# A change to a kernel

A Trainium2 kernel in Tile for eight cores. Each change is traced through the code before it is run; then its result is given, and at the end why.

## The inputs

From the reference program:

~~~python
D_MODEL = 1024
BATCH = 1
SEQ = 256
DEPTH = 2
N_MIXERS = 2
N_HEADS = 16
HEAD_DIM = D_MODEL // N_HEADS
MOBA_BLOCK = 256
MOBA_TOPK = 3
Q_CHUNK = 64
CONV_WIDTH = 31
D_FF = 2816
N_SUB = 3
N_ATTN = (DEPTH + 1) // 2
N_CONV = DEPTH // 2
EPS = 1e-6
kernel_name = "moba_conformer_conv_hybrid_adaln"
_drawn_inputs = setup_float32
def setup_float32(seed: int = 0) -> dict:
    key = jax.random.key(0)
    ks = jax.random.split(key, 24)
    D = D_MODEL
    nrm = lambda k, shape, fan_in: jax.random.normal(k, shape, jnp.float32) * (fan_in ** -0.5)
    small = lambda k, shape, s: jax.random.normal(k, shape, jnp.float32) * s
    return {
        "x": jax.random.normal(ks[0], (BATCH, SEQ, D), jnp.float32),
        "c": jax.random.normal(ks[1], (BATCH, D), jnp.float32),
        "norm_g": 1.0 + small(ks[2], (DEPTH, N_SUB, D), 0.02),
        "ada_w": nrm(ks[3], (DEPTH, D, N_SUB * 3 * D), D),
        "ada_b": small(ks[4], (DEPTH, N_SUB * 3 * D), 0.02),
        "ffn_w_in": nrm(ks[5], (DEPTH, 2, D, 2 * D_FF), D),
        "ffn_w_out": nrm(ks[6], (DEPTH, 2, D_FF, D), D_FF),
        "attn_w_qkv": nrm(ks[7], (N_ATTN, D, 3 * N_HEADS * HEAD_DIM), D),
        "attn_g_q": 1.0 + small(ks[8], (N_ATTN, HEAD_DIM), 0.02),
        "attn_g_k": 1.0 + small(ks[9], (N_ATTN, HEAD_DIM), 0.02),
        "attn_w_o": nrm(ks[10], (N_ATTN, N_HEADS * HEAD_DIM, D), N_HEADS * HEAD_DIM),
        "conv_w_pw1": nrm(ks[11], (N_CONV, D, 2 * D), D),
        "conv_b_pw1": small(ks[12], (N_CONV, 2 * D), 0.02),
        "conv_w_dw": nrm(ks[13], (N_CONV, CONV_WIDTH, D), CONV_WIDTH),
        "conv_b_dw": small(ks[14], (N_CONV, D), 0.02),
        "conv_ln_g": 1.0 + small(ks[15], (N_CONV, D), 0.02),
        "conv_ln_b": small(ks[16], (N_CONV, D), 0.02),
        "conv_w_pw2": nrm(ks[17], (N_CONV, D, D), D),
        "conv_b_pw2": small(ks[18], (N_CONV, D), 0.02),
    }
def setup_float32(seed=0):
    import zlib
    import numpy as np
    out = dict(_drawn_inputs(seed))
    spreads = {}
    factors = {'norm_g': 3.196,
     'attn_g_q': 8.0,
     'attn_g_k': 8.0,
     'conv_b_pw1': 8.0,
     'conv_b_dw': 6.927,
     'conv_ln_g': 8.0,
     'conv_ln_b': 8.0,
     'conv_b_pw2': 5.934}
    for name, (base, spread) in spreads.items():
        noise = np.random.default_rng([zlib.crc32(name.encode()), seed]).standard_normal(out[name].shape)
        drawn = base * np.exp(spread * noise) if base else spread * noise
        out[name] = __import__('jax').numpy.asarray(drawn.astype(out[name].dtype))
    for name, factor in factors.items():
        out[name] = (out[name] * factor).astype(out[name].dtype)
    return out
def setup_inputs():
    return {k: jnp.asarray(v).astype(jnp.bfloat16) for k, v in setup_float32(0).items()}
~~~

## The kernel

This version passes the check below. Lines that stand in the diff are not repeated here, as marked.

~~~python
import numpy as np
import concourse.bass as bass
from concourse import mybir
BF = mybir.dt.bfloat16
HF = mybir.dt.float16
F32 = mybir.dt.float32
I32 = mybir.dt.int32
ALU = mybir.AluOpType
ACT = mybir.ActivationFunctionType
AX = mybir.AxisListType
# ... lines 11 to 17 stand in the diff
        "ada_w": (None, ALL, None),
        "ffn_w_out": (None, None, ALL, None),
        "attn_w_o": (None, ALL, None),
        "conv_w_pw2": (None, ALL, None),
# ... lines 22 to 27 stand in the diff
    d = (k - 128 - q).astype(np.float32)
    d[d > 0] = -1e30
    slopes = np.array([2.0 ** (-8.0 * (h + 1) / 16) for h in range(16)], np.float32)
    sl = np.repeat(slopes.reshape(8, 1, 2), 128, axis=1).reshape(1024, 2)
    return d, np.ascontiguousarray(sl)
def kernel(tc, ins, outs):
    nc = tc.nc
    V, S, P, T = nc.vector, nc.scalar, nc.gpsimd, nc.tensor
    out = outs[0]
    dist_np, slope_np = alibi_tables()
    dist_d = nc.inline_tensor(dist_np, name="alibi_dist")
    slope_d = nc.inline_tensor(slope_np, name="alibi_slope")
    from contextlib import ExitStack
    with ExitStack() as st:
        W = st.enter_context(tc.sbuf_pool(name="wts", bufs=1))
        X = st.enter_context(tc.sbuf_pool(name="xch", bufs=1))
        K = st.enter_context(tc.sbuf_pool(name="wrk", bufs=2))
        PS = st.enter_context(tc.psum_pool(name="ps", bufs=1))
# ... lines 46 to 57 stand in the diff
            src = ins["ada_w"][j // 3, :, (j % 3) * 3072:(j % 3) * 3072 + 3072]
            for v in range(3):
                if j == 0:
                    nc.scalar.dma_start(out=t[:, 1024 * v:1024 * v + 1024], in_=src[:, 1024 * v:1024 * v + 1024])
# ... lines 62 to 87 stand in the diff
            d = nc.sync.dma_start(out=out_, in_=in_)
            if len(chain) >= DEPTH:
                tc.add_manual_dep(d.ins, chain[-DEPTH].ins.name,
                                  mybir.DependencyInfo(mybir.DependencyClass.Sync, mybir.DependencyReason.DATA), reason="pace")
            chain.append(d)
        def load_wi(n):
            l, w = n // 2, n % 2
            t = W.tile([128, 8, 2, 352], BF, tag="wi", bufs=3, name=f"wi{n}")
            for kt in range(8):
                src = ins["ffn_w_in"][l, w, kt * 128:(kt + 1) * 128, :].rearrange("p (two f) -> p two f", two=2)
                bulk(t[:, kt], src[:, :, bass.ds(pid * 352, 352)])
# ... lines 99 to 115 stand in the diff
                src = ins["attn_w_qkv"][0, k4 * 256:(k4 + 1) * 256, :].rearrange("(kt p) f -> p kt f", p=128)
                bulk(wqkv[:, 2 * k4:2 * k4 + 2, m, :], src[:, :, bass.ds(pid * 128 + m * 1024, 128)])
        dist = W.tile([128, 256], F32, name="dist")
        bulk(dist[:], dist_d[:])
        wao = W.tile([128, 1024], BF, name="wao")
        bulk(wao[:], ins["attn_w_o"][0])
        load_ada(2)
        load_wi(1)
        load_wo(1)
        load_ada(3)
        load_wi(2)
        load_wo(2)
        load_ada(4)
        wp1 = W.tile([128, 8, 2, 128], BF, name="wp1")
        for k2 in range(2):
            for m in range(2):
                src = ins["conv_w_pw1"][0, k2 * 512:(k2 + 1) * 512, :].rearrange("(kt p) f -> p kt f", p=128)
                bulk(wp1[:, 4 * k2:4 * k2 + 4, m, :], src[:, :, bass.ds(pid * 128 + m * 1024, 128)])
        wp2 = W.tile([128, 1024], BF, name="wp2")
        bulk(wp2[:], ins["conv_w_pw2"][0])
# ... lines 136 to 153 stand in the diff
        rx_c = [X.tile([128, 8, 16], HF, name=f"rx_c{h}") for h in range(2)]
        rx_z = [X.tile([128, 8, 16], HF, name=f"rx_z{h}") for h in range(2)]
        rx_o = [X.tile([128, 1024], BF, name=f"rx_o{h}") for h in range(2)]
# ... lines 157 to 162 stand in the diff
            cc.wait_inc(s, inc, acquire=[dst[:]])
        c_t = W.tile([128, 1], F32, name="c_t")
        S.activation(c_t[:], c_raw[:], ACT.Tanh, scale=0.5)
        c_s = W.tile([128, 1], F32, name="c_s")
        V.tensor_scalar(c_s[:], c_t[:], 0.5, 0.5, ALU.mult, ALU.add)
        c_f = W.tile([128, 1], F32, name="c_f")
        V.tensor_tensor(c_f[:], c_s[:], c_raw[:], ALU.mult)
        c2 = W.tile([128, 2], HF, name="c2")
        V.tensor_copy(c2[:, 0:1], c_f[:])
        V.tensor_tensor(c2[:, 1:2], c_f[:], c2[:, 0:1], ALU.subtract)
        gp, shift, gate = [None] * 6, [None] * 6, [None] * 6
        def mods_send(j):
            pm = ps_s()
            for i in range(24):
                T.matmul(pm[:, 2 * i:2 * i + 2], ada[j][:, 128 * i:128 * i + 128], c2[:], start=True, stop=True)
            ms = K.tile([128, 24], F32, name="msend")
            V.tensor_reduce(ms[:], pm[:, 0:48].rearrange("p (c two) -> p c two", two=2), AX.X, ALU.add)
# ... lines 180 to 193 stand in the diff
            V.tensor_reduce(m[:], rx_m[j][:].rearrange("p r c -> p c r"), AX.X, ALU.add)
            V.tensor_tensor(m[:], m[:], b, ALU.add)
# ... lines 196 to 207 stand in the diff
            return t.rearrange("p (k a) -> p k a", k=8)
        xT = [W.tile([128, 128], F32, name=f"xT{h}") for h in range(2)]
        def load_xT():
# ... lines 211 to 348 stand in the diff
                    T.matmul(po[64 * hh:64 * hh + 64, 0:128], vS[kb][:, 64 * hh:64 * hh + 64], pts[:, hh * nk + kb, :],
# ... lines 350 to 499 stand in the diff
~~~

## The check

Each version is built for the chip and then run in the instruction-level simulator with its race detector on. The run must end, and the outputs must be finite and agree with the reference within bounds. A version can fail by a data race, a semaphore race, a deadlock, NaN or inf, wrong values, a read of memory that it has not written, or a refusal by the build. The simulator fills memory that was never written with NaN and refuses most reads of bytes that still belong to an earlier tile. Tile gives a tile its slot at its first write; tiles of one tag take their slots in the order in which the code first writes them, while other ready work may be reordered; a deadlock over slots is found when the kernel is built. The race detector takes semaphore waits and drains, with what follows from them, as order. Queue order serves between TensorE's matmuls and transposes, except in the row-tile case below; on another engine it does not order a compute instruction's write after an earlier compute instruction's read, whatever the distance. It also counts as data races, when nothing orders them, two engines on one PSUM bank and 32-partition quadrant, reads included; two matmuls from different row tiles of one tiling mode into one bank and quadrant; and two Pool instructions in which different Q7 cores both read or both write the same 16 partitions, the cores being counted from each operand's start partition. A wait on an engine's compute instruction covers its earlier compute instructions. Most reads of SBUF or PSUM bytes last written under another tensor's name are refused, padding included.

## Change 1, to the kernel above

~~~diff
--- before.py
+++ after.py
@@ -11,7 +11,9 @@
 G = [list(range(8))]
 ALL = ("core_a", "core_b", "hbm")
 EPS = 1e-6
+RS_MAGIC, RS_M, RS_N, RS_C = float(0x5F3759DF), -3.334442, 4.997493, 0.37550926
 DEPTH = 3
+MOD_GAP = (0, 8.0, 8.0, 8.0, 8.0, 8.0)
 def input_shard_spec():
     return {
         "c": (None, ALL),
@@ -22,6 +24,21 @@
         "conv_w_dw": (None, None, ALL),
         "conv_b_dw": (None, ALL),
     }
+def merge(chains):
+    ready = [t for t, _ in chains]
+    gens = [g for _, g in chains]
+    live = set(range(len(gens)))
+    free = 0.0
+    while live:
+        i = min(live, key=lambda k: (ready[k], k))
+        t = max(ready[i], free)
+        try:
+            pe, lat = gens[i].send(None)
+        except StopIteration:
+            live.discard(i)
+            continue
+        free = t + pe
+        ready[i] = free + lat
 def alibi_tables():
     q = np.arange(128)[:, None]
     k = np.arange(256)[None, :]
@@ -46,12 +63,15 @@
         def ps_up():
             return PS.tile([128, 512], F32, tag="up", bufs=4, name="ps_up")
         def ps_y():
-            return PS.tile([128, 512], F32, tag="y", bufs=2, name="ps_y")
+            return PS.tile([128, 256], F32, tag="y", bufs=4, name="ps_y")
         def ps_s():
-            return PS.tile([128, 512], F32, tag="s", bufs=2, name="ps_s")
-        pid = nc.sync.partition_id()
+            return PS.tile([128, 256], F32, tag="s", bufs=4, name="ps_s")
         c_raw = W.tile([128, 1], BF, name="c_raw")
         nc.scalar.dma_start(out=c_raw[:], in_=ins["c"][0, :].rearrange("(p o) -> p o", o=1))
+        st1 = W.tile([128, 128], BF, name="st1")
+        st2 = W.tile([128, 128], BF, name="st2")
+        nc.sync.dma_start(out=st1[0:72, :], in_=ins["ada_b"][0, :].rearrange("(r p) -> r p", p=128))
+        nc.sync.dma_start(out=st1[72:120, :], in_=ins["norm_g"].rearrange("l s (r p) -> (l s r) p", p=128))
         ada = []
         def load_ada(j):
             t = W.tile([128, 3072], BF, tag="ada", bufs=3, name="ada")
@@ -62,26 +82,17 @@
                 else:
                     bulk(t[:, 1024 * v:1024 * v + 1024], src[:, 1024 * v:1024 * v + 1024])
             ada.append(t)
+        load_ada(0)
+        pid = nc.sync.partition_id()
         x_raw = W.tile([32, 1024], BF, name="x_raw")
         for h in range(2):
             nc.sync.dma_start(out=x_raw[16 * h:16 * h + 16, :], in_=ins["x"][0, bass.ds(pid * 16 + 128 * h, 16), :])
-        st1 = W.tile([128, 128], BF, name="st1")
-        st2 = W.tile([128, 128], BF, name="st2")
-        nc.gpsimd.dma_start(out=st1[0:72, :], in_=ins["ada_b"][0, :].rearrange("(r p) -> r p", p=128))
-        nc.gpsimd.dma_start(out=st1[72:120, :], in_=ins["norm_g"].rearrange("l s (r p) -> (l s r) p", p=128))
         for i, nm in enumerate(("attn_g_q", "attn_g_k")):
-            for hh in range(2):
-                nc.gpsimd.dma_start(out=st1[120 + i:121 + i, 64 * hh:64 * hh + 64], in_=ins[nm][:, :])
-        nc.gpsimd.dma_start(out=st1[122:123, :], in_=ins["conv_b_dw"][:, :])
-        nc.sync.dma_start(out=st1[123:124, :], in_=ins["conv_b_pw1"][:, bass.ds(pid * 128, 128)])
-        nc.sync.dma_start(out=st1[124:125, :], in_=ins["conv_b_pw1"][:, bass.ds(pid * 128 + 1024, 128)])
-        nc.gpsimd.dma_start(out=st2[0:72, :], in_=ins["ada_b"][1, :].rearrange("(r p) -> r p", p=128))
-        nc.gpsimd.dma_start(out=st2[72:80, :], in_=ins["conv_ln_g"].rearrange("o (r p) -> (o r) p", p=128))
-        nc.gpsimd.dma_start(out=st2[80:88, :], in_=ins["conv_ln_b"].rearrange("o (r p) -> (o r) p", p=128))
-        nc.gpsimd.dma_start(out=st2[88:96, :], in_=ins["conv_b_pw2"].rearrange("o (r p) -> (o r) p", p=128))
-        nc.gpsimd.dma_start(out=st2[96:127, :], in_=ins["conv_w_dw"][0])
-        slope = W.tile([128, 2], F32, name="slope")
-        nc.sync.dma_start(out=slope[:], in_=slope_d[bass.ds(pid * 128, 128), :])
+            nc.sync.dma_start(out=st1[120 + i:121 + i, :].rearrange("o (u d) -> o u d", u=2),
+                              in_=ins[nm][:, None, :].broadcast_to([1, 2, 64]))
+        nc.sync.dma_start(out=st1[122:123, :], in_=ins["conv_b_dw"][:, :])
+        nc.sync.dma_start(out=st1[123:125, :],
+                          in_=ins["conv_b_pw1"].rearrange("o (m f) -> (o m) f", m=2)[:, bass.ds(pid * 128, 128)])
         wi, wo = [], []
         chain = []
         def bulk(out_, in_):
@@ -99,17 +110,33 @@
             wi.append(t)
         def load_wo(n):
             l, w = n // 2, n % 2
-            t = W.tile([128, 3, 1024], BF, tag="wo", bufs=3, name=f"wo{n}")
-            P.memset(t[0:32, 2, :], 0.0)
+            t = W.tile([128, 3, 1024], BF, tag="wo", bufs=4, name=f"wo{n}")
+            V.memset(t[0:32, 2, :], 0.0)
             src = ins["ffn_w_out"][l, w]
             bulk(t[:, 0, :], src[0:128, :])
             bulk(t[:, 1, :], src[128:256, :])
             bulk(t[32:128, 2, :], src[256:352, :])
             wo.append(t)
-        load_ada(0)
+        ident = W.tile([128, 128], HF, name="ident")
+        V.memset(ident[:], 0.0)
+        P.affine_select(out=ident[:], in_=ident[:], compare_op=ALU.not_equal, fill=1.0, base=0,
+                        pattern=[[-1, 128]], channel_multiplier=1)
+        ones = W.tile([128, 128], HF, name="ones")
+        V.memset(ones[:], 1.0)
+        epsr = W.tile([1, 256], F32, name="epsr")
+        V.memset(epsr[:], EPS)
+        oner = W.tile([1, 128], F32, name="oner")
+        V.memset(oner[:], 1.0)
         load_wi(0)
+        load_ada(1)
         load_wo(0)
-        load_ada(1)
+        nc.sync.dma_start(out=st2[0:72, :], in_=ins["ada_b"][1, :].rearrange("(r p) -> r p", p=128))
+        nc.sync.dma_start(out=st2[72:80, :], in_=ins["conv_ln_g"].rearrange("o (r p) -> (o r) p", p=128))
+        nc.sync.dma_start(out=st2[80:88, :], in_=ins["conv_ln_b"].rearrange("o (r p) -> (o r) p", p=128))
+        nc.sync.dma_start(out=st2[88:96, :], in_=ins["conv_b_pw2"].rearrange("o (r p) -> (o r) p", p=128))
+        nc.sync.dma_start(out=st2[96:127, :], in_=ins["conv_w_dw"][0])
+        slope = W.tile([128, 2], F32, name="slope")
+        nc.sync.dma_start(out=slope[:], in_=slope_d[bass.ds(pid * 128, 128), :])
         wqkv = W.tile([128, 8, 3, 128], BF, name="wqkv")
         for k4 in range(4):
             for m in range(3):
@@ -136,18 +163,6 @@
         load_ada(5)
         load_wi(3)
         load_wo(3)
-        ident = W.tile([128, 128], HF, name="ident")
-        P.memset(ident[:], 0.0)
-        P.affine_select(out=ident[:], in_=ident[:], compare_op=ALU.not_equal, fill=1.0, base=0,
-                        pattern=[[-1, 128]], channel_multiplier=1)
-        ones = W.tile([128, 128], HF, name="ones")
-        V.memset(ones[:], 1.0)
-        hsel = W.tile([128, 2], HF, name="hsel")
-        V.memset(hsel[:], 0.0)
-        V.memset(hsel[0:64, 0:1], 1.0)
-        V.memset(hsel[64:128, 1:2], 1.0)
-        identf = W.tile([128, 128], F32, name="identf")
-        V.tensor_copy(identf[:], ident[:])
         rx_m = [X.tile([128, 8, 24], F32, name=f"rx_m{j}") for j in range(6)]
         rx_h = [[X.tile([128, 8, 128], HF, name=f"rx_h{j}{h}") for h in range(2)] for j in range(6)]
         rx_y = [[X.tile([128, 8, 128], HF, name=f"rx_y{j}{h}") for h in range(2)] for j in range(6)]
@@ -157,6 +172,8 @@
         shared = rx_m + sum(rx_h, []) + sum(rx_y, []) + rx_c + rx_z + rx_o
         cc = st.enter_context(tc.collective(replica_groups=G, shared_outs=[t[:] for t in shared], sems=len(shared)))
         sem_of = {id(t): s for t, s in zip(shared, cc.sems)}
+        EN = mybir.EngineType
+        st.enter_context(tc.manual_schedule(engines={EN.PE, EN.Activation, EN.DVE, EN.Pool}))
         def send(dst, src, **kw):
             s = sem_of[id(dst)]
             inc = cc.remote_dma_broadcast_einops(dst[:], src, remote_sem=s, **kw)
@@ -180,14 +197,36 @@
             send(rx_m[j], ms[:], repeat="R p f -> S p R f")
         pst1 = W.tile([128, 128], F32, name="pst1")
         pst2 = W.tile([128, 128], F32, name="pst2")
+        hblk = W.tile([128, 128], HF, name="hblk")
+        identf = W.tile([128, 128], F32, name="identf")
+        bg2 = W.tile([128, 1], F32, name="bg2")
+        gqk = W.tile([128, 2], F32, name="gqk")
+        bias = W.tile([128, 2, 256], F32, name="bias")
+        diag = W.tile([128, 31, 128], HF, name="diag")
+        ub = W.tile([128, 288], HF, name="ub")
+        gb = W.tile([128, 8], F32, name="gb")
+        gh4 = W.tile([128, 8], F32, name="gh4")
         def params1():
             p = ps_s()
             T.matmul(p[:, 0:125], st1[0:125, :], ident[0:125, 0:125], start=True, stop=True)
             S.copy(pst1[:, 0:125], p[:, 0:125])
+            V.tensor_scalar(pst1[:, 72:120], pst1[:, 72:120], RS_C, None, ALU.mult)
         def params2():
             p = ps_s()
             T.matmul(p[:, 0:127], st2[0:127, :], ident[0:127, 0:127], start=True, stop=True)
             S.copy(pst2[:, 0:127], p[:, 0:127])
+            V.tensor_scalar(pst2[:, 72:80], pst2[:, 72:80], RS_C, None, ALU.mult)
+            V.tensor_scalar(pst2[:, 96:127], pst2[:, 96:127], 0.5, None, ALU.mult)
+        def attn_prep():
+            for hh in range(2):
+                V.tensor_scalar(bias[:, hh, :], dist[:], slope[:, hh:hh + 1], -1.0, ALU.mult, ALU.mult)
+            V.tensor_scalar(gqk[:, 0:1], pst1[:, 120:121], -0.125 * RS_C, None, ALU.mult)
+            V.tensor_scalar(gqk[:, 1:2], pst1[:, 121:122], RS_C, None, ALU.mult)
+        dn = [0]
+        def mk_diag(n):
+            for t in range(dn[0], min(31, dn[0] + n)):
+                P.tensor_scalar(diag[:, t, :], ident[:], pst2[:, 96 + t:97 + t], None, ALU.mult)
+            dn[0] += n
         def mods_fin(j):
             b = (pst1 if j < 3 else pst2)[:, 24 * (j % 3):24 * (j % 3) + 24]
             m = W.tile([128, 24], F32, name=f"mod{j}")
@@ -196,12 +235,14 @@
             g = W.tile([128, 8], F32, name=f"gp{j}")
             V.scalar_tensor_tensor(g[:], m[:, 8:16], 1.0, pst1[:, 72 + 8 * j:80 + 8 * j], ALU.add, ALU.mult)
             gp[j], shift[j] = g, m[:, 0:8]
-            if j % 3 == 1:
+            if j == 1:
                 gate[j] = m[:, 16:24]
             else:
                 gt = W.tile([128, 8], F32, name=f"gt{j}")
                 V.tensor_scalar(gt[:], m[:, 16:24], 0.5, None, ALU.mult)
                 gate[j] = gt[:]
+            if j == 4:
+                V.tensor_tensor(gb[:], m[:, 16:24], pst2[:, 88:96], ALU.mult)
         def bc(a):
             return a[:, :, None].broadcast_to([128, 8, 16])
         def v3(t):
@@ -211,138 +252,142 @@
             p = ps_s()
             for kt in range(8):
                 T.matmul(p[:, 32 * kt:32 * kt + 32], x_raw[:, 128 * kt:128 * kt + 128], ident[0:32, 0:32], start=True, stop=True)
-            pv = p[:, 0:256].rearrange("p (k a) -> p k a", k=8)
+            pv = p[:].rearrange("p (k a) -> p k a", k=8)
             for h in range(2):
                 V.tensor_copy(v3(xT[h][:]), pv[:, :, 16 * h:16 * h + 16])
-        epst = W.tile([128, 1], F32, name="epst")
-        V.memset(epst[:], EPS)
-        def rstd_of(src, n, name):
-            v = K.tile([128, n], F32, name=name + "_v")
-            y = K.tile([128, n], F32, name=name + "_y")
-            S.activation(v[:], src, ACT.Ln, bias=epst[:])
-            S.activation(y[:], v[:], ACT.Exp, scale=-0.5)
+        def rsqrt(v, shape, name):
+            y = K.tile(shape, F32, name=name + "_y")
+            a = K.tile(shape, F32, name=name + "_a")
+            V.tensor_scalar(y[:].bitcast(I32), v.bitcast(I32), -0.5, RS_MAGIC, ALU.mult, ALU.add)
+            V.tensor_tensor(a[:], y[:], y[:], ALU.mult)
+            V.tensor_tensor(a[:], a[:], v, ALU.mult)
+            V.scalar_tensor_tensor(a[:], a[:], RS_M, a[:], ALU.add, ALU.mult)
+            V.scalar_tensor_tensor(y[:], a[:], RS_N, y[:], ALU.add, ALU.mult)
             return y
-        def norm_send(j, h):
-            x = xT[h]
+        stat = {}
+        def norm_a(j, h, x):
             sq = K.tile([128, 128], HF, name="sq")
-            S.activation(sq[:], x[:], ACT.Square, scale=1.0 / 32)
+            S.activation(sq[:], x, ACT.Square, scale=1.0 / 32)
             p = ps_s()
+            T.matmul(p[:, 0:16], oner[:], epsr[:, 0:16], start=True, stop=False)
             for kt in range(8):
-                T.matmul(p[:, 0:16], ones[:], sq[:, 16 * kt:16 * kt + 16], start=(kt == 0), stop=(kt == 7))
+                T.matmul(p[:, 0:16], ones[:], sq[:, 16 * kt:16 * kt + 16], start=False, stop=(kt == 7))
+            stat[h] = p
+        def norm_b(j, h, x):
             xg = K.tile([128, 128], F32, name="xg")
-            P.tensor_tensor(v3(xg[:]), v3(x[:]), bc(gp[j]), ALU.mult)
-            r = rstd_of(p[:, 0:16], 16, "rstd")
+            V.tensor_tensor(v3(xg[:]), v3(x), bc(gp[j]), ALU.mult)
+            return xg
+        def norm_c(j, h, xg, r):
             V.tensor_tensor(v3(xg[:]), v3(xg[:]), r[:, None, :].broadcast_to([128, 8, 16]), ALU.mult)
             hs = K.tile([128, 128], HF, name="hs", bufs=3)
             V.tensor_tensor(v3(hs[:]), v3(xg[:]), bc(shift[j]), ALU.add)
             send(rx_h[j][h], hs[:], repeat="R p f -> S p R f")
+        def resid(j, h):
+            p = ps_s()
+            T.matmul(p[:, 0:128], identf[:], xT[h][:], start=True, stop=False)
+            for r in range(8):
+                T.matmul(p[:, 0:128], ident[:], rx_y[j][h][:, r, :], start=False, stop=(r == 7))
+            x = p[:, 0:128]
+            xg = norm_b(j + 1, h, x)
+            norm_a(j + 1, h, x)
+            S.copy(xT[h][:], x)
+            yield 1.0, 0.2
+            r = rsqrt(stat[h][:, 0:16], [128, 16], "rs")
+            norm_c(j + 1, h, xg, r)
+            yield 0.0, 3.6
         def hk(j, h, kt):
             return rx_h[j][h][:].rearrange("p r (k a) -> p k r a", k=8)[:, kt]
-        def proj_send(j, h, lhs, rhs, nk):
+        def proj_send(j, h, g, lhs, rhs, nk):
             ys = K.tile([128, 8, 128], HF, name="ys", tag="ys", bufs=3)
-            for half in range(2):
+            yv = ys[:].rearrange("p s (k a) -> p k s a", k=8)
+            for q in range(4):
                 py = ps_y()
-                for o in range(4):
-                    oo = half * 4 + o
+                for o in range(2):
                     for i in range(nk):
-                        T.matmul(py[:, 128 * o:128 * o + 128], lhs(i, oo), rhs(i), start=(i == 0), stop=(i == nk - 1))
-                dst = ys[:].rearrange("p s (k a) -> p k s a", k=8)[:, 4 * half:4 * half + 4]
-                src = py[:].rearrange("p (k s a) -> p k s a", k=4, s=8)
-                if half == 0:
-                    for o in range(4):
-                        S.activation(dst[:, o], src[:, o], ACT.Identity, scale=gate[j][:, o:o + 1])
-                else:
-                    V.tensor_tensor(ys[:].rearrange("p s (k a) -> p k s a", k=8)[:, 4:8], src,
-                                    gate[j][:, 4:8, None, None].broadcast_to([128, 4, 8, 16]), ALU.mult)
-            send(rx_y[j][h], ys[:], rearrange="R p S f -> S p R f")
-        def resid(j, h):
-            p = ps_s()
-            for r in range(8):
-                T.matmul(p[:, 0:128], ident[:], rx_y[j][h][:, r, :], start=(r == 0), stop=(r == 7))
-            V.tensor_tensor(xT[h][:], xT[h][:], p[:, 0:128], ALU.add)
+                        T.matmul(py[:, 128 * o:128 * o + 128], lhs(i, 2 * q + o), rhs(i), start=(i == 0), stop=(i == nk - 1))
+                src = py[:].rearrange("p (k s a) -> p k s a", k=2, s=8)
+                na = (0, 2, 0, 1)[q]
+                for o in range(na):
+                    S.activation(yv[:, 2 * q + o], src[:, o], ACT.Identity, scale=g[:, 2 * q + o:2 * q + o + 1])
+                if na < 2:
+                    V.tensor_tensor(yv[:, 2 * q + na:2 * q + 2], src[:, na:2],
+                                    g[:, 2 * q + na:2 * q + 2, None, None].broadcast_to([128, 2 - na, 8, 16]), ALU.mult)
+                if q == 3:
+                    send(rx_y[j][h], ys[:], rearrange="R p S f -> S p R f")
+                yield 0.135 * nk, (2.3 if q == 3 else 0.0)
         OFF = (0, 128, 224)
-        gts = {}
-        def ffn_up(j, n, h):
+        def ffn(j, n, h):
             pa, pb = ps_up(), ps_up()
+            g = K.tile([128, 3, 128], HF, name="g")
             for two, pp in ((0, pa), (1, pb)):
                 for i in range(3):
                     for kt in range(8):
                         T.matmul(pp[:, 128 * i:128 * i + 128], wi[n][:, kt, two, OFF[i]:OFF[i] + 128], hk(j, h, kt),
                                  start=(kt == 0), stop=(kt == 7))
-            th = K.tile([128, 384], F32, name="th")
-            S.activation(th[:], pa[:, 0:384], ACT.Tanh, scale=0.5)
-            sg = K.tile([128, 384], F32, name="sg")
-            V.scalar_tensor_tensor(sg[:], th[:], 1.0, pa[:, 0:384], ALU.add, ALU.mult)
-            g = K.tile([128, 3, 128], HF, name="g")
+                    if i < 2:
+                        yield 0.54, 0.0
+                if two == 0:
+                    th = K.tile([128, 384], F32, name="th")
+                    S.activation(th[:], pa[:, 0:384], ACT.Tanh, scale=0.5)
+                    sg = K.tile([128, 384], F32, name="sg")
+                    V.scalar_tensor_tensor(sg[:], th[:], 1.0, pa[:, 0:384], ALU.add, ALU.mult)
+                    yield 0.54, 0.0
             V.scalar_tensor_tensor(g[:].rearrange("p i t -> p (i t)"), sg[:], 0.5, pb[:, 0:384], ALU.mult, ALU.mult)
-            gts[(j, h)] = g
-        def ffn_down(j, n, h):
-            g = gts[(j, h)]
-            proj_send(j, h, lambda i, o: wo[n][:, i, 128 * o:128 * o + 128], lambda i: g[:, i, :], 3)
-        bias = W.tile([128, 2, 256], F32, name="bias")
-        gq8 = W.tile([128, 1], F32, name="gq8")
-        def attn_prep():
-            for hh in range(2):
-                V.tensor_scalar(bias[:, hh, :], dist[:], slope[:, hh:hh + 1], None, ALU.mult)
-            V.tensor_scalar(gq8[:], pst1[:, 120:121], 0.125, None, ALU.mult)
+            yield 0.54, 0.8
+            yield from proj_send(j, h, gate[j], lambda i, o: wo[n][:, i, 128 * o:128 * o + 128], lambda i: g[:, i, :], 3)
         kT = [W.tile([128, 128], HF, name=f"kT{h}") for h in range(2)]
         vS = [W.tile([128, 128], HF, name=f"vS{h}") for h in range(2)]
         def attn(j, h):
             p = ps_up()
-            for m in range(3):
+            sq = K.tile([128, 256], HF, name="qsq", bufs=1)
+            for m in (1, 0):
                 for kt in range(8):
                     T.matmul(p[:, 128 * m:128 * m + 128], wqkv[:, kt, m, :], hk(j, h, kt), start=(kt == 0), stop=(kt == 7))
-            sq = K.tile([128, 256], HF, name="qsq", bufs=1)
-            S.activation(sq[:], p[:, 0:256], ACT.Square, scale=0.125)
+                S.activation(sq[:, 128 * m:128 * m + 128], p[:, 128 * m:128 * m + 128], ACT.Square, scale=0.125)
+                yield 0.54, 0.0
+            pvt = ps_s()
+            for kt in range(8):
+                T.matmul(pvt[:, 0:128], wqkv[:, kt, 2, :], hk(j, h, kt), start=(kt == 0), stop=(kt == 7))
+            vT = K.tile([128, 128], HF, name="vT")
+            S.copy(vT[:], pvt[:, 0:128])
             pm = ps_s()
-            for m in range(2):
-                T.matmul(pm[:, 2 * m:2 * m + 2], sq[:, 128 * m:128 * m + 128], hsel[:], start=True, stop=True)
-            r4 = rstd_of(pm[:, 0:4], 4, "r4")
-            L = K.tile([128, 4, 64], F32, name="L", bufs=1)
-            V.tensor_copy(L[:], r4[:, :, None].broadcast_to([128, 4, 64]))
-            pr = ps_s()
-            for m in range(2):
-                T.matmul(pr[:, 128 * m:128 * m + 128], L[:, 2 * m:2 * m + 2, :].rearrange("p a b -> p (a b)"), identf[:],
-                         start=True, stop=True)
-            rb = K.tile([128, 256], F32, name="rb", bufs=1)
-            S.copy(rb[:], pr[:, 0:256])
-            qT = K.tile([128, 128], HF, name="qT")
-            V.scalar_tensor_tensor(qT[:], p[:, 0:128], gq8[:], rb[:, 0:128], ALU.mult, ALU.mult)
-            V.scalar_tensor_tensor(kT[h][:], p[:, 128:256], pst1[:, 121:122], rb[:, 128:256], ALU.mult, ALU.mult)
-            vT = K.tile([128, 128], HF, name="vT")
-            S.copy(vT[:], p[:, 256:384])
+            T.matmul(pm[:], oner[:], epsr[:], start=True, stop=False)
+            T.matmul(pm[:], hblk[:], sq[:], start=False, stop=True)
             pv = ps_s()
             T.matmul(pv[:, 0:128], vT[:], ident[:], start=True, stop=True)
             S.copy(vS[h][:], pv[:, 0:128])
+            r = rsqrt(pm[:], [128, 256], "r4")
+            qT = K.tile([128, 128], HF, name="qT")
+            V.scalar_tensor_tensor(kT[h][:], p[:, 128:256], gqk[:, 1:2], r[:, 128:256], ALU.mult, ALU.mult)
+            V.scalar_tensor_tensor(qT[:], p[:, 0:128], gqk[:, 0:1], r[:, 0:128], ALU.mult, ALU.mult)
+            yield 1.3, 3.0
             nk = h + 1
+            sc = K.tile([128, 2, 128 * nk], F32, name=f"sc{h}", bufs=1)
+            mn = K.tile([128, 2], F32, name="mn")
+            pe = K.tile([128, 2, 128 * nk], HF, name=f"pe{h}", bufs=1)
+            sm = K.tile([128, 2], F32, name="sm")
+            rs = K.tile([128, 2], F32, name="rs2")
+            dg = K.tile([128, 2, 128], HF, name="dg")
             pcs = [ps_up(), ps_up()]
             for hh in range(2):
                 for kb in range(nk):
                     T.matmul(pcs[hh][:, 128 * kb:128 * kb + 128], qT[64 * hh:64 * hh + 64, :], kT[kb][64 * hh:64 * hh + 64, :],
                              start=True, stop=True)
-            sc = K.tile([128, 2, 128 * nk], F32, name=f"sc{h}", bufs=1)
-            mx = K.tile([128, 2], F32, name="mx")
-            nmx = K.tile([128, 2], F32, name="nmx")
+                V.tensor_tensor_reduce(sc[:, hh, :], pcs[hh][:, 0:128 * nk], bias[:, hh, 256 - 128 * nk:256], 1.0, 3e38,
+                                       ALU.add, ALU.min, mn[:, hh:hh + 1])
+                S.activation(pe[:, hh, :], sc[:, hh, :], ACT.Exp, scale=-1.0, bias=mn[:, hh:hh + 1], accum_out=sm[:, hh:hh + 1])
             for hh in range(2):
-                V.tensor_tensor_reduce(sc[:, hh, :], pcs[hh][:, 0:128 * nk], bias[:, hh, 256 - 128 * nk:256], 1.0, -3e38,
-                                       ALU.add, ALU.max, mx[:, hh:hh + 1])
-            V.tensor_scalar(nmx[:], mx[:], -1.0, None, ALU.mult)
-            pe = K.tile([128, 2, 128 * nk], HF, name=f"pe{h}", bufs=1)
-            sm = K.tile([128, 2], F32, name="sm")
-            for hh in range(2):
-                S.activation(pe[:, hh, :], sc[:, hh, :], ACT.Exp, bias=nmx[:, hh:hh + 1], accum_out=sm[:, hh:hh + 1])
-            rs = K.tile([128, 2], F32, name="rs")
-            V.reciprocal(rs[:], sm[:])
-            pn = K.tile([128, 2, 128 * nk], HF, name=f"pn{h}", bufs=1)
-            for hh in range(2):
-                V.tensor_scalar(pn[:, hh, :], pe[:, hh, :], rs[:, hh:hh + 1], None, ALU.mult)
+                V.reciprocal(rs[:, hh:hh + 1], sm[:, hh:hh + 1])
+                V.tensor_scalar(dg[:, hh, :], ident[:], rs[:, hh:hh + 1], None, ALU.mult)
+            yield 0.14 * nk, 2.0
             pt = ps_up()
+            pts = K.tile([128, 2 * nk, 128], HF, name=f"pts{h}", bufs=1)
             for hh in range(2):
                 for kb in range(nk):
                     i = hh * nk + kb
-                    T.matmul(pt[:, 128 * i:128 * i + 128], pn[:, hh, 128 * kb:128 * kb + 128], ident[:], start=True, stop=True)
-            pts = K.tile([128, 2 * nk, 128], HF, name=f"pts{h}", bufs=1)
+                    T.matmul(pt[:, 128 * i:128 * i + 128], pe[:, hh, 128 * kb:128 * kb + 128], dg[:, hh, :], start=True, stop=True)
             S.copy(pts[:].rearrange("p i t -> p (i t)"), pt[:, 0:256 * nk])
+            yield 0.14 * nk, 0.8
             po = ps_s()
             for hh in range(2):
                 for kb in range(nk):
@@ -350,150 +395,112 @@
                              start=(kb == 0), stop=(kb == nk - 1))
             o = K.tile([128, 128], HF, name="o")
             V.tensor_copy(o[:], po[:, 0:128])
-            proj_send(j, h, lambda i, oo: wao[:, 128 * oo:128 * oo + 128], lambda i: o[:], 1)
-        diag = W.tile([128, 31, 128], HF, name="diag")
-        ub = W.tile([128, 288], HF, name="ub")
-        bg2 = W.tile([128, 1], F32, name="bg2")
-        gb = W.tile([128, 8], F32, name="gb")
-        def conv_prep():
-            params2()
-            V.memset(ub[:, 0:30], 0.0)
-            V.tensor_scalar(bg2[:], pst1[:, 124:125], 0.5, None, ALU.mult)
-        dn = [0]
-        def mk_diag(n):
-            for t in range(dn[0], min(31, dn[0] + n)):
-                V.tensor_scalar(diag[:, t, :], ident[:], pst2[:, 96 + t:97 + t], 0.5, ALU.mult, ALU.mult)
-            dn[0] += n
-        def conv_a(j, h):
+            yield 0.14 * nk, 0.5
+            yield from proj_send(j, h, gate[j], lambda i, oo: wao[:, 128 * oo:128 * oo + 128], lambda i: o[:], 1)
+        def conv(j, h):
             p = ps_up()
+            th = K.tile([128, 128], F32, name="cth")
             for m in (1, 0):
                 for kt in range(8):
                     T.matmul(p[:, 128 * m:128 * m + 128], wp1[:, kt, m, :], hk(j, h, kt), start=(kt == 0), stop=(kt == 7))
-            th = K.tile([128, 128], F32, name="cth")
-            S.activation(th[:], p[:, 128:256], ACT.Tanh, scale=0.5, bias=bg2[:])
+                if m == 1:
+                    S.activation(th[:], p[:, 128:256], ACT.Tanh, scale=0.5, bias=bg2[:])
+                    yield 0.54, 0.0
             aa = K.tile([128, 128], F32, name="caa")
-            S.activation(aa[:], p[:, 0:128], ACT.Identity, bias=pst1[:, 123:124])
+            V.tensor_scalar(aa[:], p[:, 0:128], pst1[:, 123:124], None, ALU.add)
             V.scalar_tensor_tensor(ub[:, 30 + 128 * h:158 + 128 * h], th[:], 1.0, aa[:], ALU.add, ALU.mult)
+            yield 0.54, 0.9
             pc = ps_up()
             for t in range(31):
                 T.matmul(pc[:, 0:128], diag[:, t, :], ub[:, 128 * h + t:128 * h + t + 128], start=(t == 0), stop=(t == 30))
             cs = K.tile([128, 128], HF, name="cs")
             S.activation(cs[:], pc[:, 0:128], ACT.Identity, bias=pst1[:, 122:123])
             send(rx_c[h], cs[:].rearrange("p (s a) -> p s a", s=8), rearrange="R p S f -> S p R f")
-        def conv_b(j, h):
+            yield 2.1, 1.8
             u = rx_c[h]
             sq = K.tile([128, 8, 16], HF, name="usq")
             S.activation(sq[:], u[:], ACT.Square, scale=1.0 / 32)
-            p = ps_s()
+            ps = ps_s()
             for r in range(8):
-                T.matmul(p[:, 0:16], ones[:], u[:, r, :], start=(r == 0), stop=(r == 7))
-            for r in range(8):
-                T.matmul(p[:, 16:32], ones[:], sq[:, r, :], start=(r == 0), stop=(r == 7))
+                T.matmul(ps[:, 0:16], ones[:], u[:, r, :], start=(r == 0), stop=(r == 7))
             mean = K.tile([128, 16], F32, name="mean")
-            V.tensor_scalar(mean[:], p[:, 0:16], 1.0 / 1024, None, ALU.mult)
+            V.tensor_scalar(mean[:], ps[:, 0:16], 1.0 / 1024, None, ALU.mult)
+            z = K.tile([128, 8, 16], F32, name="z")
+            V.tensor_tensor(z[:], u[:], mean[:, None, :].broadcast_to([128, 8, 16]), ALU.subtract)
             m2 = K.tile([128, 16], F32, name="m2")
             V.tensor_tensor(m2[:], mean[:], mean[:], ALU.mult)
+            pq = ps_s()
+            for r in range(8):
+                T.matmul(pq[:, 0:16], ones[:], sq[:, r, :], start=(r == 0), stop=(r == 7))
             var = K.tile([128, 16], F32, name="var")
-            V.tensor_tensor(var[:], p[:, 16:32], m2[:], ALU.subtract)
-            r = rstd_of(var[:], 16, "lrstd")
-            z = K.tile([128, 8, 16], F32, name="z")
-            V.tensor_tensor(z[:], u[:], mean[:, None, :].broadcast_to([128, 8, 16]), ALU.subtract)
+            V.scalar_tensor_tensor(var[:], pq[:, 0:16], EPS, m2[:], ALU.add, ALU.subtract)
+            V.tensor_tensor(z[:], z[:], bc(pst2[:, 72:80]), ALU.mult)
+            r = rsqrt(var[:], [128, 16], "rs")
             V.tensor_tensor(z[:], z[:], r[:, None, :].broadcast_to([128, 8, 16]), ALU.mult)
-            V.tensor_tensor(z[:], z[:], bc(pst2[:, 72:80]), ALU.mult)
             V.tensor_tensor(z[:], z[:], bc(pst2[:, 80:88]), ALU.add)
-            th = K.tile([128, 8, 16], F32, name="zth")
-            S.activation(th[:], z[:], ACT.Tanh, scale=0.5)
-            V.scalar_tensor_tensor(z[:], th[:], 1.0, z[:], ALU.add, ALU.mult)
+            tz = K.tile([128, 8, 16], F32, name="zth")
+            S.activation(tz[:], z[:], ACT.Tanh, scale=0.5)
             zs = K.tile([128, 8, 16], HF, name="zs")
-            V.tensor_scalar(zs[:], z[:], 0.5, None, ALU.mult)
+            V.scalar_tensor_tensor(zs[:], tz[:], 1.0, z[:], ALU.add, ALU.mult)
             send(rx_z[h], zs[:], rearrange="R p S f -> S p R f")
             V.tensor_tensor(v3(xT[h][:]), v3(xT[h][:]), bc(gb), ALU.add)
-        def conv_c(j, h):
+            yield 0.6, 5.5
             zr = rx_z[h][:].rearrange("p r a -> p (r a)")
-            proj_send(j, h, lambda i, oo: wp2[:, 128 * oo:128 * oo + 128], lambda i: zr, 1)
+            yield from proj_send(j, h, gate[j], lambda i, oo: wp2[:, 128 * oo:128 * oo + 128], lambda i: zr, 1)
         def emit_out(h):
+            p = ps_s()
+            T.matmul(p[:, 0:128], identf[:], xT[h][:], start=True, stop=False)
+            for r in range(8):
+                T.matmul(p[:, 0:128], ident[:], rx_y[5][h][:, r, :], start=False, stop=(r == 7))
             xb = K.tile([128, 128], BF, name="xb")
-            V.tensor_copy(xb[:], xT[h][:])
+            V.tensor_copy(xb[:], p[:, 0:128])
+            yield 0.8, 0.4
             ob = K.tile([16, 1024], BF, name="ob", tag="ys", bufs=3)
-            for half in range(2):
-                p = ps_y()
-                for k in range(4):
-                    kt = half * 4 + k
-                    T.matmul(p[0:16, 128 * k:128 * k + 128], xb[:, 16 * kt:16 * kt + 16], ident[:], start=True, stop=True)
-                if half == 0:
-                    S.copy(ob[:, 0:512], p[0:16, :])
-                else:
-                    V.tensor_copy(ob[:, 512:1024], p[0:16, :])
+            for q in range(4):
+                po = ps_y()
+                for k in range(2):
+                    kt = q * 2 + k
+                    T.matmul(po[0:16, 128 * k:128 * k + 128], xb[:, 16 * kt:16 * kt + 16], ident[:], start=True, stop=True)
+                (V.tensor_copy if q % 2 else S.copy)(ob[:, 256 * q:256 * q + 256], po[0:16, :])
             send(rx_o[h], ob[:], repeat="R p f -> S (R p) f")
             nc.sync.dma_start(out=out[0, 128 * h:128 * h + 128, :], in_=rx_o[h][:])
+            yield 0.6, 0.0
+        def half(h):
+            for j in range(6):
+                if j == 1:
+                    yield from attn(j, h)
+                elif j == 4:
+                    yield from conv(j, h)
+                else:
+                    yield from ffn(j, (0, 0, 1, 2, 2, 3)[j], h)
+                if j < 5:
+                    yield from resid(j, h)
+            yield from emit_out(h)
+        def mods():
+            for j in range(1, 6):
+                mods_send(j)
+                mk_diag(8)
+                yield 0.6, 4.0
+                if j == 1:
+                    params2()
+                    attn_prep()
+                    V.tensor_scalar(bg2[:], pst1[:, 124:125], 0.5, None, ALU.mult)
+                mods_fin(j)
+                yield 0.0, MOD_GAP[j]
         mods_send(0)
         load_xT()
+        V.tensor_copy(identf[:], ident[:])
+        V.memset(hblk[:], 0.0)
+        V.memset(hblk[0:64, 0:64], 1.0)
+        V.memset(hblk[64:128, 64:128], 1.0)
+        V.memset(ub[:, 0:30], 0.0)
         params1()
-        conv_prep()
+        rs0 = []
+        for h in range(2):
+            norm_a(0, h, xT[h][:])
+            rs0.append(rsqrt(stat[h][:, 0:16], [128, 16], "rs"))
         mods_fin(0)
-        norm_send(0, 0)
-        norm_send(0, 1)
-        ffn_up(0, 0, 0)
-        mk_diag(8)
-        ffn_down(0, 0, 0)
-        mods_send(1)
-        ffn_up(0, 0, 1)
-        mods_fin(1)
-        attn_prep()
-        resid(0, 0)
-        norm_send(1, 0)
-        ffn_down(0, 0, 1)
-        mods_send(2)
-        attn(1, 0)
-        mods_fin(2)
-        resid(0, 1)
-        norm_send(1, 1)
-        mk_diag(8)
-        resid(1, 0)
-        norm_send(2, 0)
-        attn(1, 1)
-        mods_send(3)
-        ffn_up(2, 1, 0)
-        ffn_down(2, 1, 0)
-        mods_fin(3)
-        resid(1, 1)
-        norm_send(2, 1)
-        mk_diag(8)
-        ffn_up(2, 1, 1)
-        resid(2, 0)
-        norm_send(3, 0)
-        ffn_down(2, 1, 1)
-        mods_send(4)
-        ffn_up(3, 2, 0)
-        mods_fin(4)
-        V.tensor_tensor(gb[:], gate[4], pst2[:, 88:96], ALU.mult)
-        mk_diag(8)
-        resid(2, 1)
-        norm_send(3, 1)
-        ffn_down(3, 2, 0)
-        mods_send(5)
-        ffn_up(3, 2, 1)
-        mods_fin(5)
-        resid(3, 0)
-        norm_send(4, 0)
-        ffn_down(3, 2, 1)
-        conv_a(4, 0)
-        resid(3, 1)
-        norm_send(4, 1)
-        conv_b(4, 0)
-        conv_a(4, 1)
-        conv_c(4, 0)
-        conv_b(4, 1)
-        resid(4, 0)
-        norm_send(5, 0)
-        conv_c(4, 1)
-        ffn_up(5, 3, 0)
-        resid(4, 1)
-        norm_send(5, 1)
-        ffn_down(5, 3, 0)
-        ffn_up(5, 3, 1)
-        resid(5, 0)
-        emit_out(0)
-        ffn_down(5, 3, 1)
-        resid(5, 1)
-        emit_out(1)
+        for h in range(2):
+            xg = norm_b(0, h, xT[h][:])
+            norm_c(0, h, xg, rs0[h])
+        merge([(0.0, half(0)), (0.8, half(1)), (4.0, mods())])
~~~

### Trace

1. The hunks in order:
- Constants RS_C etc. and MOD_GAP.
- `merge`, a host-side list scheduler.
- Tags y and s go from [128,512] with bufs 2 to [128,256] with bufs 4.
- st1/st2 loads move to the sync queue; load_ada(0) and pid are reordered.
- Tag wo goes to bufs 4, with its memset on VectorE.
- placeholder
- manual_schedule covers PE, Activation, DVE and Pool.
- New W tiles hblk, gqk, gh4; the declarations of identf, bg2, bias, diag, ub, gb move.
- params, attn_prep, mk_diag (now on Pool) and mods_fin are rewritten.
- rsqrt replaces Ln/Exp; norm is split into `norm_a`, `norm_b` and `norm_c`; resid, proj, ffn, attn, conv and emit_out become generators.
- The flat driver becomes `half`, `mods` and `merge`.

2. PSUM space. Tag up is 4 × 2 KiB, y is 4 × 1 KiB, s is 4 × 1 KiB: 8 + 4 + 4 = 16 KiB, the whole partition when tiles are packed. If each tile were padded to a full bank, the count would be 12 banks against the 8 that the Trainium skill gives. Which of these the pool does is not in the printed lines. Packed, two s tiles share a bank, so a start on one clears written-bits of the other. In `norm_a`, `resid`, the pm pair of `attn` and `proj_send`, every accumulation group is emitted whole between yields, so no open group is interrupted. Packing also raises the question of two engines in one bank, for which the separation would have to come from the builder's bank tracking. This stays open as a secondary risk.

3. Early load order. `load_ada(0)` runs before `bulk` and `chain` exist. With j == 0 it takes only `nc.scalar.dma_start`, so the missing name is not called. st1 rows: 0–71, 72–119, 120, 121, 122 and 123–124 are all written, and `params1` reads 0:125. st2 rows 0–126 are written, and `params2` reads 0:127. These close.

4. rsqrt arithmetic. At a = 1 the polynomial is 1 − 3.334442 + 4.997493 = 2.663051, and times 0.37550926 it is 1.0000. The factor is placed in norm_g (72:120), gqk and conv_ln_g (72:80), once for each rsqrt. The values close. In `norm_a` and `attn`, EPS enters by a K=1 fp32 matmul with start=True, followed by start=False matmuls over the same columns and partitions, which accumulate.

5. Attention signs. q carries −0.125·RS_C and bias carries −1, so sc is the negated score. The min is −max, and `ACT.Exp, scale=-1.0, bias=mn` gives exp(score − max). The normalisation sits in dg, a diagonal of 1/sum, applied by the transpose matmul. Correct.

6. Conv factors. zs is now twice silu, and gate[4] is halved because the condition became `j == 1`. gb uses the full m[:, 16:24]. The diagonal's 0.5 moved into `pst2[:, 96:127]` inside `params2`. So any diagonal must be built after `params2`, which leads to the next question.

7. Who writes pst2 before `mk_diag` reads it? The reader is `P.tensor_scalar(diag[:, t, :], ident[:], pst2[:, 96 + t:97 + t], None, ALU.mult)`. The only writers are `S.copy(pst2[:, 0:127], p[:, 0:127])` and the two scalings after it, all in `params2`. The old driver called `conv_prep()`, hence `params2()`, before the first `mk_diag(8)`. That block is removed. The new lead-in calls `mods_send(0)`, `load_xT()` and `params1()`; `params2` is not among them.

The first trip of `mods`, j = 1:
- `mods_send(1)`.
- `mk_diag(8)`, with dn = 0: t = 0..7 reads pst2 columns 96..103.
- `yield 0.6, 4.0`.
- Only on the next resume: `if j == 1: params2()`.

Every emission order keeps this, since one generator runs its own lines in sequence.

8. Can the dependency tracking turn this round? Tile follows accesses in the order in which they are traced. The eight Pool reads come before any write of pst2, so they can have no read-after-write edge to the later copy; if anything, the copy waits for the reads. manual_schedule also holds Activation and Pool to written order. pst2 is a W tile with its own name and no earlier writer. Columns 96..103 are therefore never written when read, and the first eight of 31 diagonals are formed from them. The later trips j = 2, 3, 4 (t = 8..15, 16..23, 24..30) read after `params2` and are fine.

9. Does merge bring `mods_fin(j)` before `resid(j-1)`, which needs gp[j]? Run by hand from 0, 0.8 and 4.0:
- mods(1) goes out at about 4.86, ready 9.46.
- Half 0 finishes its projection with ready near 11.81.
- mods_fin(1) is emitted at about 9.9, before resid(0, 0).
- mods then sleeps 8: send 2 is near 18 and fin 2 near 23, against resid(1) near 32.
- fin 3 is near 36 against about 50; later gaps are as wide.

No None operand arises, so the driver does build the faulty reads.

10. Remaining places. gh4 is declared and never used. ub[:, 0:30], hblk and identf are written in the lead-in, before their readers. `emit_out` reads rx_y[5] after its send is emitted by the same half. Pool touches only SBUF in mk_diag, which is legal.

11. Weighing. Step 7 is certain on every schedule: eight Pool instructions read pst2 before its first write. It would be met as a refused read of unwritten memory, ahead of any NaN propagating through diag into the convolution. The PSUM packing of step 2 could make the build refuse first, but only if small tiles are padded to whole banks. The forecast is a read of memory that was never written.

Verdict before the run: it reads memory that it has not written, or goes out of bounds (chance of passing: 4 in 100).

### Result

The version was refused by the build.

~~~text
ValueError: Not enough space for pool "ps" with 24 kb per partition, max_allocated=0 in MemoryType.PSUM. There was 8 banks left
Pool allocated at kernel.py:73
~~~

## Trying a fix

The message gives pool "ps" 24 kb per partition against 8 banks left. `ps_up` asks for four 2 KiB tiles, and the change made `ps_y` and `ps_s` four each of [128, 256] F32, 1 KiB. A PSUM tile is padded to a bank, so the pool needs 4 + 4 + 4 = 12 banks, 24 kb; before it was 4 + 2 + 2. Four banks must go. `py` lives within one step, while `stat[h]` crosses a yield, so both helpers share one tag of four.

Two more faults are mended. Step 7 found `mk_diag` ahead of `params2`. Counting `merge` out, half 0 emits its first `attn` step at 17.41 and half 1 its own at 17.95, before half 0's matmul reads `qsq`. With `bufs=1` half 1's Square needs a slot freed only behind it. It needs two.

~~~diff
--- before.py
+++ after.py
@@ -64,5 +64,5 @@
             return PS.tile([128, 512], F32, tag="up", bufs=4, name="ps_up")
         def ps_y():
-            return PS.tile([128, 256], F32, tag="y", bufs=4, name="ps_y")
+            return PS.tile([128, 256], F32, tag="s", bufs=4, name="ps_y")
         def ps_s():
             return PS.tile([128, 256], F32, tag="s", bufs=4, name="ps_s")
@@ -340,5 +340,5 @@
         def attn(j, h):
             p = ps_up()
-            sq = K.tile([128, 256], HF, name="qsq", bufs=1)
+            sq = K.tile([128, 256], HF, name="qsq", bufs=2)
             for m in (1, 0):
                 for kt in range(8):
@@ -480,5 +480,4 @@
             for j in range(1, 6):
                 mods_send(j)
-                mk_diag(8)
                 yield 0.6, 4.0
                 if j == 1:
@@ -486,4 +485,5 @@
                     attn_prep()
                     V.tensor_scalar(bg2[:], pst1[:, 124:125], 0.5, None, ALU.mult)
+                mk_diag(8)
                 mods_fin(j)
                 yield 0.0, MOD_GAP[j]
~~~

Tags up and s now take 4 + 4 = 8 banks. Across two `resid` steps at most three s tiles are live, so four slots suffice. `mk_diag` follows `params2`, and its fourth trip still precedes `conv`. The second `qsq` slot costs 512 bytes of SBUF, where the printed tiles sum to roughly 204 KiB of 208. The risks left are that space total, a slot cycle under the fixed order and the untested rsqrt and remote sends. Chance of passing: 66 in 100.

The patched version passed the check.

The run bears out the bank count: 8 banks fit and the check passes. It does not prove the `mk_diag` move or the second `qsq` slot, which no run tested alone. Nothing was run on a chip. The patch cures the fault. It gives up separate slots for y and s, eight in all, for four shared ones. Two slots each for y and s would also make 8 banks.

## Why change 1 failed

The rule that decides the case is that a PSUM tile takes at least a whole 2 KiB bank, however small its shape. It is Tile's allocation rule; the Trainium skill's page on PSUM gives the 8 banks per partition. Before the change the three tags filled them exactly.

Two further rules rest on the code. Tracking orders a read only after writes traced before it, so a first use must follow its first write. Under a fixed engine order, a tile that lives across a yield can need a slot for each generator that holds one at the same time: a shared slot deadlocks when the use that frees it stands behind, or depends on something behind, the write that waits for it.

On a chip. The build refuses this version, so no program exists and nothing reaches a chip.

The trace in hindsight. Step 2 formed the right count, 12 banks against 8, then left it open with "Which of these the pool does is not in the printed lines" and carried on with a packed sum of 16 KiB.

Step 11 then ranked a fault of the run above one of the build. The build comes first, and this refusal was certain.

The second fault, in steps 6 to 8, is sound as code reading: `mk_diag(8)` stood before `params2()` on the first trip of `mods`. It was not run alone. In the patched version `mk_diag(8)` follows `params2()`.

Step 9 ran `merge` by hand only for `mods_fin` against `resid`. The same count carried into `attn` would have raised the question of `qsq`, which had one slot for two interleaved halves.

To carry over. When a change splits PSUM tiles into smaller ones and raises `bufs`, count banks as the sum of `bufs` over the tags, at least one bank per tile whatever its width, and compare with 8 before tracing any run-time fault.
